# A change to a kernel

A Trainium2 kernel in raw Bass. Each change is traced through the code before it is run; then its result is given, and at the end why.

## The inputs

From the reference program:

~~~python
D_MODEL = 1024
BATCH = 1
SEQ = 1024
DEPTH = 1
CTX_LEN = 256
GRID_W = 64
N_MIXERS = 4
GROUP_WIDTH = D_MODEL // N_MIXERS
HEAD_DIM = 64
N_HEADS = GROUP_WIDTH // HEAD_DIM
CHUNK = 64
CONV_K = 3
GLA_GATE_RANK = 16
GLA_GATE_NORM = 16.0
RWKV_DECAY_RANK = 32
RWKV_A_RANK = 32
RWKV_G_RANK = 64
RWKV_GN_EPS = 64e-5
SSM_STATE = 128
SSM_GROUPS = 2
SSM_HPG = N_HEADS // SSM_GROUPS
SSM_XBC = GROUP_WIDTH + 2 * SSM_GROUPS * SSM_STATE
N_EXPERTS = 64
TOP_K = 8
EXPERT_DIM = 256
SHARED_DIM = 256
ROUTED_SCALE = 2.5
MOE_BLOCK = 128
RMS_EPS = 1e-6
IN_SPLITS = (
    GROUP_WIDTH, GROUP_WIDTH, GROUP_WIDTH, GROUP_WIDTH, GLA_GATE_RANK, GLA_GATE_RANK,
    GROUP_WIDTH, GROUP_WIDTH, GROUP_WIDTH, RWKV_DECAY_RANK, RWKV_DECAY_RANK, RWKV_A_RANK, RWKV_G_RANK,
    GROUP_WIDTH, SSM_XBC, N_HEADS, N_HEADS,
    3 * GROUP_WIDTH, GROUP_WIDTH, N_HEADS, N_HEADS, N_HEADS, N_HEADS,
)
IN_WIDTH = sum(IN_SPLITS)
kernel_name = "hymba_style_bidir_hybrid_moe_block"
~~~

The reference program's inputs, by name, type and shape:

~~~text
x: float32 [1, 1024, 1024]
c: float32 [1, 1024]
ctx: float32 [1, 256, 1024]
c_ctx: float32 [1024]
norm1_g: float32 [1, 1024]
norm2_g: float32 [1, 1024]
w_mod: float32 [1, 1024, 6144]
b_mod: float32 [1, 6144]
w_in: float32 [1, 1024, 4056]
w_out: float32 [1, 1024, 1024]
gla_gate_w2: float32 [1, 2, 16, 256]
gla_gate_b: float32 [1, 2, 256]
gla_norm_g: float32 [1, 256]
rwkv_w_w2: float32 [1, 2, 32, 256]
rwkv_w0: float32 [1, 2, 256]
rwkv_a_w2: float32 [1, 32, 256]
rwkv_a0: float32 [1, 256]
rwkv_g_w2: float32 [1, 64, 256]
rwkv_k_k: float32 [1, 256]
rwkv_k_a: float32 [1, 256]
rwkv_r_k: float32 [1, 4, 64]
rwkv_ln_g: float32 [1, 256]
rwkv_ln_b: float32 [1, 256]
ssm_conv_w: float32 [1, 3, 3, 768]
ssm_conv_b: float32 [1, 768]
ssm_A_log: float32 [1, 2, 4]
ssm_dt_bias: float32 [1, 2, 4]
ssm_D: float32 [1, 4]
ssm_norm_g: float32 [1, 256]
dn_conv_w: float32 [1, 3, 3, 768]
dn_A_log: float32 [1, 2, 4]
dn_dt_bias: float32 [1, 2, 4]
dn_norm_g: float32 [1, 256]
router_w: float32 [1, 1024, 64]
router_bias: float32 [1, 64]
exp_w_gate: float32 [1, 64, 1024, 256]
exp_w_up: float32 [1, 64, 1024, 256]
exp_w_down: float32 [1, 64, 256, 1024]
sh_w_gate: float32 [1, 1024, 256]
sh_w_up: float32 [1, 1024, 256]
sh_w_down: float32 [1, 256, 1024]
final_norm_g: float32 [1024]
~~~

## The kernel

This version passes the check below. Parts that the changes do not touch are left out, as marked.

~~~python
import concourse.bass as bass
from concourse import mybir
from contextlib import ExitStack
F32 = mybir.dt.float32
I32 = mybir.dt.int32
U32 = mybir.dt.uint32
ALU = mybir.AluOpType
ACT = mybir.ActivationFunctionType
AX = mybir.AxisListType
P = 128
D = 1024
KC = D // P
SEQ, CTX = 1024, 256
# ... lines 14 to 17 left out
NH, HD = 4, 64
# ... lines 19 to 22 left out
NE, TOPK, ED = 64, 8, 256
# ... lines 24 to 35 left out
class Carve:
    def __init__(self, arena, at):
        self.arena, self.at = arena, at
    def take(self, *shape):
# ... lines 40 to 47 left out
        elif len(shape) == 3:
            view = view.rearrange("p (a b c) -> p a b c", a=shape[0], b=shape[1])
        elif len(shape) == 4:
# ... lines 51 to 97 left out
def constants(nc, k, pool, made, ident_made):
# ... lines 99 to 101 left out
    for buf, value in todo:
        nc.gpsimd.memset(buf, value).then_inc(made, 1)
        n += 1
    pool.wait_ge(made, n)
    nc.gpsimd.affine_select(out=k.ident, in_=k.ident, compare_op=ALU.not_equal, fill=1.0, base=0,
                            pattern=[[-1, P]], channel_multiplier=1).then_inc(ident_made, 1)
    for buf, op, base, cm, step, fill in (
            (k.ge, ALU.is_ge, 0, -1, 1, 0.0), (k.gt, ALU.is_gt, 0, -1, 1, 0.0),
            (k.le, ALU.is_ge, 0, 1, -1, 0.0), (k.lt, ALU.is_gt, 0, 1, -1, 0.0)):
        nc.gpsimd.affine_select(out=buf, in_=buf, compare_op=op, fill=fill, base=base,
                                pattern=[[step, P]], channel_multiplier=cm).then_inc(made, 1)
        n += 1
    for b in (16, 32, 64):
        v = k.blk[b].rearrange("p (n b) -> p n b", b=b)
        nc.gpsimd.affine_select(out=v, in_=v, compare_op=ALU.is_ge, fill=0.0, base=0,
                                pattern=[[-b, P // b], [0, b]], channel_multiplier=1).then_inc(made, 1)
        n += 1
        pool.wait_ge(made, n)
        nc.gpsimd.affine_select(out=v, in_=v, compare_op=ALU.is_ge, fill=0.0, base=b - 1,
                                pattern=[[b, P // b], [0, b]], channel_multiplier=-1).then_inc(made, 1)
        n += 1
    pool.wait_ge(made, n)
    TT = nc.gpsimd.tensor_tensor
    TT(k.lvl[32], k.blk[32], k.blk[16], ALU.subtract).then_inc(made, 1)
    TT(k.lvl[64], k.blk[64], k.blk[32], ALU.subtract).then_inc(made, 1)
    TT(k.lvl[128], k.ones, k.blk[64], ALU.subtract).then_inc(made, 1)
    for d in range(2):
        incl = k.incl[d]
        TT(k.glamask[d], incl, k.blk[64], ALU.mult).then_inc(made, 1)
        TT(k.dmask[d], k.strict[d], k.blk[16], ALU.mult).then_inc(made, 1)
        TT(k.dmaskT[d], k.strictT[d], k.blk[16], ALU.mult).then_inc(made, 1)
        nc.gpsimd.tensor_scalar(k.cap[d], incl, -1.0, BIG, ALU.add, ALU.mult).then_inc(made, 1)
        nc.gpsimd.tensor_scalar(k.floor[d], k.strict[d], -1.0, -BIG, ALU.add, ALU.mult).then_inc(made, 1)
        n += 5
    n += 3
    pool.wait_ge(made, n)
    for d in range(2):
        nc.gpsimd.tensor_scalar(k.glacum[d], k.glamask[d], 1.0 / 16.0, None, ALU.mult).then_inc(made, 1)
        n += 1
    pool.wait_ge(made, n)
def front(nc, k, ctx, cr, x, ctx_in, c, c_ctx, w_mod, b_mod, norm1_g):
    sem = lambda n: ctx.semaphore(n)
    made, ident_made, zeroed = sem("constants_made"), sem("identity_made"), sem("vectors_zeroed")
# ... lines 145 to 147 left out
    sq, xn_ready, turned, out = (sem("squares_summed"), sem("xn_ready"), sem("x_turned"),
# ... lines 149 to 151 left out
    W = cr.take(2, KC, D)
    X = cr.take(NT, D)
    R = cr.take(512)
# ... lines 155 to 165 left out
    with nc.Block() as block:
        @block.gpsimd
        def _(pool):
            nc.gpsimd.memset(sc, 0.0).then_inc(zeroed, 1)
            constants(nc, k, pool, made, ident_made)
# ... lines 171 to 183 left out
        def _(act):
# ... lines 185 to 193 left out
            for g, (j, a, b) in enumerate(groups):
                for c_ in range(KC // 2):
                    act.wait_ge(turned, g * KC + c_ + 1)
# ... lines 197 to 200 left out
        def _(pe):
# ... lines 202 to 214 left out
            for g, (j, a, b) in enumerate(groups):
# ... lines 216 to 218 left out
                for c_ in range(KC):
# ... lines 220 to 224 left out
                    last.then_inc(turned, 1)
        @block.vector
        def _(dve):
# ... lines 228 to 251 left out
            for g, (j, a, b) in enumerate(groups):
                for c_ in range(KC // 2, KC):
                    dve.wait_ge(turned, g * KC + c_ + 1)
# ... lines 255 to 260 left out
class LateModulation:
# ... lines 262 to 295 left out
    def leave(self, act):
        act.wait_ge(self.used, KC)
        self.nc.scalar.copy(self.R, self.k.ps[0][:, :]).then_inc(self.rows_out, 1)
def gla(nc, k, ctx, cr, w_in, gate_w2, gate_b, norm_g, y_dram, c, w_mod, b_mod, norm2_g):
# ... lines 300 to 310 left out
    S, SM, tmp, tmp2 = cr.take(2, 2, 2 * HD), cr.take(2, 2, HD), cr.take(2, 2, HD), cr.take(2, 2, HD)
    glT, W2 = cr.take(TOK), cr.take(2 * GW)
    CH, DS = cr.take(4 * NT), cr.take(2 * GW)
    WG, low_end = cr.take(KC, 32), cr.at
    W = W0, cr.take(KC, 2 * GW)
# ... lines 316 to 318 left out
    SQ, GS, Y = (post.take(XT, GW) for _ in range(3))
# ... lines 320 to 329 left out
    turned, vec_in = sem("mod_columns"), sem("mod_vectors_loaded")
# ... lines 331 to 345 left out
    score, update, masked, state, result, result_out, vch = (sem("scores"), sem("updates"), sem("masked"), sem("state"),
                                                             sem("result"), sem("result_out"), sem("dve_chain"))
# ... lines 348 to 356 left out
    def product(p):
        g, t = p // NT, p % NT
        width = 2 * GW if t >= CT else GW
        at = GW if (g == 0 and t < CT) else 0
        return g, t, slice(at, at + width), slice(g * 2 * GW + at, g * 2 * GW + at + width), width
    with nc.Block() as block:
# ... lines 363 to 385 left out
        def _(pe):
# ... lines 387 to 421 left out
            for p in range(NPROD):
                g, t, ws, _to, width = product(p)
# ... lines 424 to 435 left out
                elif p < NT + NT // 2:
                    for n in range(2):
                        chunk_sums(2 * (p - NT) + n)
                elif p == NT + NT // 2:
# ... lines 440 to 449 left out
            def turn(i, d):
                pe.wait_ge(scaled, 2 * i + d + 1)
                for n in range(4):
                    last = nc.tensor.transpose(pt[d][:, n * P:(n + 1) * P], QK[:, i % 2, d, n * P:(n + 1) * P],
                                               k.ident)
                last.then_inc(qk_turned, 1)
# ... lines 456 to 493 left out
            for i in range(NT):
# ... lines 495 to 501 left out
                for d in range(2):
                    if live(i + 1):
                        turn(i + 1, d)
# ... lines 505 to 507 left out
        def _(act):
# ... lines 509 to 515 left out
            for p in range(NPROD):
                _g, t, _ws, to, width = product(p)
                if p % 2 == 0:
                    act.wait_ge(done, p + 1)
                    nc.scalar.copy(QKVG[:, t, to], k.ps[p % 4][:, 0:width]).then_inc(out[0], 1)
# ... lines 521 to 537 left out
            for i in range(NT):
                if i + 2 < NT:
                    exponents(i + 2)
                if live(i + 1):
                    for d in range(2):
                        act.wait_ge(qk_turned, 2 * (i + 1 - CT) + d + 1)
                        turned = pt[d].rearrange("p (n m) -> p n m", n=4)
                        to = QT[:, (i + 1) % 2, d].rearrange("p (h m) -> p h m", h=NH)
                        nc.scalar.copy(KT[:, (i + 1) % 2, d].rearrange("p (n m) -> p n m", n=2), turned[:, 2:4])
                        nc.scalar.copy(to[0:HD, 0::2], turned[0:HD, 0:2])
                        nc.scalar.copy(to[HD:P, 1::2], turned[HD:P, 0:2]).then_inc(turned_out, 1)
        @block.vector
        def _(dve):
# ... lines 551 to 572 left out
            for p in range(NPROD):
                _g, t, _ws, to, width = product(p)
# ... lines 575 to 629 left out
    with nc.Block() as block:
# ... lines 631 to 643 left out
        def _(pe):
# ... lines 645 to 648 left out
            last.then_inc(turned, 1)
# ... lines 650 to 655 left out
        def _(dve):
# ... lines 657 to 668 left out
            dve.wait_ge(turned, 1)
# ... lines 670 to 677 left out
def mamba(nc, k, ctx, cr, w_in, conv_w, conv_b, a_log, dt_bias, d_skip, norm_g, y_dram, c, w_mod, b_mod):
    sem = lambda n: ctx.semaphore("ssm_" + n)
    C = cr.take(6, TOK)
    T = cr.take(NT, 4 * P)
# ... lines 682 to 684 left out
    U = cr.take(6, TOK)
    DTT, ID4, WDT = cr.take(TOK), cr.take(2 * NH), cr.take(KC, 32)
    W = [cr.take(KC, 384), cr.take(KC, 384)]
# ... lines 688 to 709 left out
    with nc.Block() as block:
# ... lines 711 to 725 left out
        def _(pe):
# ... lines 727 to 733 left out
            def turn(t):
                if t == 0:
                    pe.wait_ge(csilu, 4)
                    pe.wait_ge(taps_out, 1)
                    pe.wait_ge(v_ready, 1)
                if t >= 4:
                    pe.wait_ge(t_out, t - 3)
                for m in range(4):
                    last = nc.tensor.transpose(k.ps[4 + t % 4][:, m * P:(m + 1) * P], C[:, m, t * P:(t + 1) * P], k.ident)
                last.then_inc(tr, 1)
            for p, (m, (a, w)) in enumerate(mains):
# ... lines 745 to 774 left out
                for t in (2 * (p - TURN_AT), 2 * (p - TURN_AT) + 1):
                    if 0 <= t < NT:
                        turn(t)
        @block.scalar
        def _(act):
            def leave(lo, hi):
                for p in range(lo, hi):
                    m, (a, w) = mains[p]
                    act.wait_ge(done, p + 1)
                    if m < 6:
                        nc.scalar.copy(U[:, m, a:a + w], k.ps[p % 4][:, 0:w]).then_inc(out, 1)
                    else:
                        nc.scalar.copy(Z[:, a // P - CT, :], k.ps[p % 4][:, 0:GW]).then_inc(out, 1)
                    for t in (2 * (p - 1 - TURN_AT), 2 * (p - 1 - TURN_AT) + 1):
                        if 0 <= t < NT:
                            act.wait_ge(tr, t + 1)
                            nc.scalar.copy(T[:, t], k.ps[4 + t % 4][:, :]).then_inc(t_out, 1)
# ... lines 792 to 797 left out
            for n, (a, w) in enumerate(blocks):
                act.wait_ge(dt_done, n + 1)
                nc.scalar.copy(DTT[:, a:a + w], k.ps[4 + n][:, 0:w]).then_inc(dtt_out, 1)
# ... lines 801 to 850 left out
    S, tmp, tmp2 = cr.take(2, GW), cr.take(2, GW), cr.take(2, GW)
# ... lines 852 to 854 left out
    SEL = cr.take(2, P)
# ... lines 856 to 865 left out
    with nc.Block() as block:
# ... lines 867 to 881 left out
        def _(pe):
# ... lines 883 to 901 left out
            def products(i, d):
# ... lines 903 to 918 left out
                if i + 1 < NT:
                    for g in range(2):
                        c = slice(GW + g * P, GW + (g + 1) * P)
                        last = nc.tensor.matmul(k.ps[4 + d][:, c], T[:, t, c], XE[:, i % 2, d, g * P:(g + 1) * P],
# ... lines 923 to 932 left out
        def _(act):
            def decays(i):
                if i >= 2:
                    act.wait_ge(closed, step(i - 2, 1))
                for d in range(2):
                    t = tile(i, d)
                    for h in range(NH):
                        c = slice(h * HD, (h + 1) * HD)
                        last = nc.scalar.activation(XD[:, i % 2, d, c], T[:, t, c], ACT.Identity,
# ... lines 942 to 996 left out
                    capped(i + 1, 0)
                close(i, 0)
                if i + 1 < NT:
                    capped(i + 1, 1)
                    if live(i + 1):
                        mix(i + 1, 0)
                close(i, 1)
                if live(i + 1):
                    mix(i + 1, 1)
    cr = Carve(cr.arena, top)
    par_in, silu, ready, written, vch2 = (sem("post_loaded"), sem("post_silu"), sem("post_ready"), sem("post_written"),
                                          sem("post_chain"))
    gain, dsk = cr.take(GW), cr.take(NH)
    Y, SQ, GS = (cr.take(XT, GW) for _ in range(3))
    ss, rs, rt = (cr.take(XT * 2) for _ in range(3))
    with nc.Block() as block:
        @block.sync
        def _(sp):
            sp.dma_start(gain, norm_g[0:1, :].to_broadcast([P, GW])).then_inc(par_in, 16)
            sp.dma_start(dsk, d_skip[0:1, :].to_broadcast([P, NH])).then_inc(par_in, 16)
            late.load(sp, 5, KC)
            sp.wait_ge(ready, 1)
            write_out(sp, Y, y_dram, 1, written)
        @block.scalar
        def _(act):
            late.silu(act)
            nc.scalar.activation(GS, Z, ACT.Silu).then_inc(silu, 1)
            late.leave(act)
        @block.tensor
        def _(pe):
            late.products(pe, lambda w, h: w[:, h * 512:(h + 1) * 512])
            pe.wait_ge(picks, 4)
            pe.wait_ge(late.rows_out, 1)
            for n in range(2):
                r = slice(64 * n, 64 * n + 64)
                for h in range(2):
                    last = nc.tensor.matmul(k.ps[1 + 2 * n + h][:, :], SEL[r, h], late.R[r, :], start=True, stop=True)
            last.then_inc(spread, 1)
        @block.vector
        def _(dve):
            chain = Chain(dve, vch2)
            dve.wait_ge(par_in, 32)
            for h in range(NH):
                c = slice(h * HD, (h + 1) * HD)
                last = nc.vector.scalar_tensor_tensor(Y[:, :, c], T[:, CT:, c], dsk[:, h:h + 1], O[:, 0, :, c],
                                                      ALU.mult, ALU.add)
            chain(last)
            chain(nc.vector.tensor_tensor(Y, Y, O[:, 1], ALU.add))
            dve.wait_ge(silu, 1)
            chain(nc.vector.tensor_tensor(Y, Y, GS, ALU.mult))
            chain(nc.vector.tensor_tensor(SQ, Y, Y, ALU.mult))
            groups = lambda b: b.rearrange("p t (g n) -> p (t g) n", g=2)
            chain(nc.vector.tensor_reduce(ss, groups(SQ), AX.X, ALU.add))
            chain(nc.vector.tensor_scalar(ss, ss, 1.0 / P, RMS_EPS, ALU.mult, ALU.add))
            rsqrt(nc, chain, ss, rs, rt)
            chain(nc.vector.tensor_tensor(groups(Y), groups(Y), over(rs, P), ALU.mult))
            nc.vector.tensor_tensor(Y, Y, each(gain, XT), ALU.mult).then_inc(ready, 1)
            dve.wait_ge(gates_b, 32)
            dve.wait_ge(spread, 1)
            for n in range(2):
                for h in range(2):
                    g = k.gate[n][:, h * 512:(h + 1) * 512]
                    nc.vector.tensor_tensor(g, g, k.ps[1 + 2 * n + h][:, :], ALU.add)
def half(n):
    return slice(HD * n, HD * n + HD)
def chunk(step, d):
    return step if d == 0 else (2 * CT - 1 - step if step < 2 * CT else 2 * NT + 2 * CT - 1 - step)
class Halves:
    def __init__(self, nc, k, cr):
        self.strict, self.causal = cr.take(2, HD), cr.take(2, HD)
        self.b16, self.l32, self.l64, self.ident = (cr.take(HD) for _ in range(4))
    def build(self, nc, k, chain):
        for a in range(2):
            r = half(a)
            for d in range(2):
                nc.vector.tensor_scalar(self.strict[r, d], k.strict[d][r, r], -1.0, BIG, ALU.add, ALU.mult)
                nc.vector.tensor_copy(self.causal[r, d], k.cap[d][r, r])
            nc.vector.tensor_copy(self.b16[r], k.blk[16][r, r])
            nc.vector.tensor_copy(self.l32[r], k.lvl[32][r, r])
            nc.vector.tensor_copy(self.l64[r], k.lvl[64][r, r])
# ... lines 1077 to 1087 stand in the diff
        self.M, self.N, self.X, self.T = (cr.take(8, HD) for _ in range(4))
        self.pe_s, self.act_s, self.dve_s = sem("inv_products"), sem("inv_act_copies"), sem("inv_dve_results")
    def pe_done(self, eng, p, what):
        eng.wait_ge(self.pe_s, p * self.NPE + self.PE_AT[what])
    def act_done(self, eng, p, what):
        eng.wait_ge(self.act_s, p * self.NACT + self.ACT_AT[what])
    def dve_done(self, eng, p, what):
        eng.wait_ge(self.dve_s, p * self.NDVE + self.DVE_AT[what])
    def product(self, bank, lhsT, rhs):
        for x in range(8):
            for a in range(2):
                r = half(a)
# ... lines 1100 to 1124 stand in the diff
            self.dve_done(pe, p, "y8")
            self.product(1, N32, Y)
        elif k == 6:
            self.act_done(pe, p, "t32")
            self.dve_done(pe, p, "y8_turned")
            self.product(2, self.X, self.T)
        elif k == 7:
            self.dve_done(pe, p, "y32")
            self.product(1, N64, Y)
        elif k == 8:
            self.act_done(pe, p, "t64")
# ... lines 1136 to 1148 stand in the diff
        turn = lambda dst, src: self.nc.vector.transpose(flat(dst), flat(src)).then_inc(self.dve_s, 1)
        def add(made, before):
            self.pe_done(dve, p, made)
            self.dve_done(dve, p, before)
            self.nc.vector.tensor_tensor(Y, Y, self.banks[2].rearrange("p (x j) -> p x j", x=8),
                                         ALU.add).then_inc(self.dve_s, 1)
        if k == 0:
            turn(self.M, self.N0[:, p % 2])
# ... lines 1157 to 1169 stand in the diff
            add("y8", "y4")
        elif k == 5:
            self.dve_done(dve, p, "y8")
            turn(self.X, Y)
        elif k == 6:
            add("y32", "y8")
            self.dve_done(dve, p, "y32")
            turn(self.X, Y)
        elif k == 8:
            add("y64", "y32")
def convolved(nc, chain, U, C, WC, cts, n_ct, lo):
    grid = lambda buf, ct: buf[:, ct, CTX:].rearrange("p (r c) -> p r c", c=GRID)
    for ct in cts:
        last = nc.vector.tensor_scalar(C[:, ct, lo:], U[:, ct, lo:], WC[:, 4 * n_ct + ct:4 * n_ct + ct + 1], None, ALU.mult)
    chain(last)
    for tap in (0, 1, 2, 3, 5, 6, 7, 8):
        dr, dc = tap // 3 - 1, tap % 3 - 1
        r0, r1 = max(0, -dr), ROWS - max(0, dr)
        c0, c1 = max(0, -dc), GRID - max(0, dc)
        for ct in cts:
            w = WC[:, tap * n_ct + ct:tap * n_ct + ct + 1]
            o = grid(C, ct)[:, r0:r1, c0:c1]
            last = nc.vector.scalar_tensor_tensor(o, grid(U, ct)[:, r0 + dr:r1 + dr, c0 + dc:c1 + dc], w, o,
                                                  ALU.mult, ALU.add)
            if dr == 0 and lo == 0:
                a, b = max(0, -dc), CTX - max(0, dc)
                o = C[:, ct, a:b]
                last = nc.vector.scalar_tensor_tensor(o, U[:, ct, a + dc:b + dc], w, o, ALU.mult, ALU.add)
        if tap < 8:
            chain(last)
    return last
NCH = 2 * NT
def deltanet(nc, k, ctx, cr, w_in, conv_w, a_log, dt_bias, norm_g, yT_dram):
    sem = lambda n: ctx.semaphore("dn_" + n)
    hv = heads
    H = Halves(nc, k, cr)
    C, ZT = cr.take(6, TOK), cr.take(2, TOK)
    TKV = cr.take(NCH, 4, HD)
    BETA, G, TOT, LK, LQ = cr.take(NCH, 2, 2), cr.take(NCH, 2, 2), cr.take(NCH, 2, 2), cr.take(NCH, 2), cr.take(NCH, 2)
    A1, B, Q, CA, CQ, CK, GL = (cr.take(NCH, 2, 2) for _ in range(7))
    keep = cr.at
    U = cr.take(6, TOK)
    SQ = U
    BAT, ID4, WBA = cr.take(TOK), cr.take(16), cr.take(KC, 32)
    W = [cr.take(KC, 384), cr.take(KC, 384)]
    TAPS = 54
    WR, WC = cr.take(P), cr.take(TAPS)
    RAW, V, SG, SU, SW, SL = (cr.take(NCH, 4, 2) for _ in range(6))
    GC, SS = cr.take(NCH, 2, 2), cr.take(2, NCH, 2)
    par, bias, al = cr.take(2, 2 * NH), cr.take(2, 2), cr.take(2, 2)
    view = w_in[0].rearrange("(p c) n -> p c n", c=KC)
    ba_in, qk_in, kv_in, z_in, taps_in, par_in = (sem("ba_w_loaded"), [sem(f"qk_w_{c}_loaded") for c in range(KC // 2)],
                                                  sem("kv_w_loaded"), sem("z_w_loaded"), sem("taps_loaded"),
                                                  sem("rates_loaded"))
    pad, id4, ba_done, bat_out, qk_used, done, out = (sem("ba_w_padded"), sem("stacked_identity"), sem("ba_done"),
                                                      sem("ba_out"), sem("qk_w_used"), sem("product_done"),
                                                      sem("product_out"))
    taps_turned, taps_out, acc, silu, ach, vch = (sem("taps_turned"), sem("taps_out"), sem("conv_sum_done"),
                                                  sem("conv_silu_done"), sem("rates_act_chain"), sem("rates_chain"))
    sq, small, grams = sem("squares"), sem("gates_turned"), sem("norms_summed")
    raw, u_rdy, e_rdy, w_rdy, l_rdy, gc_rdy, cum, cum_out, cols, tr = (
        sem("gates_raw"), sem("abs_ready"), sem("exp_ready"), sem("one_plus_ready"), sem("ln_ready"),
        sem("decays_ready"), sem("cumulated"), sem("cumulated_out"), sem("columns_ready"), sem("chunks_turned"))
    t_out = [sem("chunks_out_by_act"), sem("chunks_out_by_dve")]
    eal, lnk = sem("exp_a"), sem("norm_logs")
    blocks = [(0, 512), (512, 512), (1024, 256)]
    late = [(CTX, 512), (CTX + 512, 512)]
    mains = [(m, span) for m in range(8) for span in (blocks if 2 <= m < 6 else late)]
    ends = [max(p for p, (m, _s) in enumerate(mains) if m <= 2 * pair + 1) + 1 for pair in range(3)]
    RAW_AT, TAPS_AT, CUM_AT, Q_AT, K_AT, TURN_AT = 0, 1, 3, 10, 14, 17
    with nc.Block() as block:
        @block.sync
        def _(sp):
            sp.wait_ge(pad, 1)
            sp.dma_start(WBA[:, :, 0:16], view[:, :, D_BA:D_BA + 16]).then_inc(ba_in, 16)
            for c in range(KC // 2):
                cs = slice(2 * c, 2 * c + 2)
                sp.dma_start(W[0][:, cs], view[:, cs, D_QKV:D_QKV + 384]).then_inc(qk_in[c], 16)
            sp.dma_start(WR[0:TAPS, :], conv_w.rearrange("a kh kw (ct p) -> (a kh kw ct) p", p=P)).then_inc(taps_in, 16)
            sp.dma_start(par[:, 0], dt_bias.rearrange("a d h -> a (d h)").to_broadcast([P, 2 * NH])).then_inc(par_in, 16)
# ... lines 1250 to 1254 left out
        def _(pe):
# ... lines 1256 to 1262 left out
            def norms(pair):
                pe.wait_ge(sq, pair + 1)
                for m in (2 * pair, 2 * pair + 1):
                    for n in range(NCH):
                        src = SQ[:, m, n * HD:(n + 1) * HD] if pair == 1 or n * HD >= CTX else SQ[:, m, CTX:CTX + HD]
                        for a in range(2):
                            at = (pair * NCH + n) * 2 + m % 2
                            last = nc.tensor.matmul(k.ps[7][half(a), at:at + 1], src[half(a)], k.ones[half(a), 0:1],
# ... lines 1271 to 1345 left out
        def _(act):
            chain = Chain(act, ach)
            def leave(lo, hi):
                for p in range(lo, hi):
                    m, (a, w) = mains[p]
                    act.wait_ge(done, p + 1)
                    dst = U[:, m, a:a + w] if m < 6 else ZT[:, m - 6, a:a + w]
                    nc.scalar.copy(dst, k.ps[p % 4][:, 0:w]).then_inc(out, 1)
# ... lines 1354 to 1363 left out
            for n, (a, w) in enumerate(blocks):
                act.wait_ge(ba_done, n + 1)
                nc.scalar.copy(BAT[:, a:a + w], k.ps[4 + n][:, 0:w]).then_inc(bat_out, 1)
# ... lines 1367 to 1387 left out
            for n in (0, 2, 4):
                act.wait_ge(tr, n + 1)
                nc.scalar.copy(*turned_to(n)).then_inc(t_out[0], 1)
            leave(len(mains) - 1, len(mains))
            gated(2)
            for n in (6, 8):
                act.wait_ge(tr, n + 1)
                nc.scalar.copy(*turned_to(n)).then_inc(t_out[0], 1)
# ... lines 1396 to 1469 left out
    S, t1, t2, RHS, UU, TQ = (cr.take(4, HD) for _ in range(6))
# ... lines 1471 to 1483 left out
    with nc.Block() as block:
        @block.tensor
        def _(pe):
# ... lines 1487 to 1540 left out
            def solve(p, u):
                s = 2 * p + u
                if u == 0:
                    inv.dve_done(pe, p, "y64")
# ... lines 1545 to 1580 left out
        def _(pool):
            TT = nc.gpsimd.tensor_tensor
            def terms(dst, cols, masks, p, done):
                for d in range(2):
                    for u in range(2):
                        c = chunk(2 * p + u, d)
                        x = d * 4 + u * 2
                        last = TT(dst[:, x:x + 2], over(cols[:, c, d], HD), each(masks[:, d], 2), ALU.add)
                last.then_inc(done, 1)
            def gram_k(p):
# ... lines 1591 to 1593 left out
                if p >= 2:
                    inv.pe_done(pool, p - 2, "t64")
                pool.wait_ge(n_rdy, p + 1)
                TT(inv.N0[:, p % 2], NF, each(H.b16, 8), ALU.mult)
# ... lines 1598 to 1617 left out
        def _(act):
# ... lines 1619 to 1626 left out
            def solve(p, u):
                s = 2 * p + u
                act.wait_ge(us, s + 1)
                nc.scalar.copy(UU.rearrange("p x j -> p (x j)"), b_u[:, 0:GW]).then_inc(uu, 1)
# ... lines 1631 to 1633 left out
        def _(dve):
# ... lines 1635 to 1655 left out
            def scaled(dst, src, cols, s):
                for d in range(2):
                    last = TT(dst[:, 2 * d:2 * d + 2], src[:, 2 * d:2 * d + 2], over(cols[:, chunk(s, d), d], HD),
# ... lines 1659 to 1719 left out
def turned_out(nc, k, ctx, cr, name, O, GZ, norm_g, yT_dram):
    sem = lambda n: ctx.semaphore(name + "_post_" + n)
    gain_in, ready, tr, yr, written, vch = (sem("gain_loaded"), sem("normed"), sem("turned"), sem("y_ready"),
                                            sem("written"), sem("chain"))
    gain = cr.take(2)
    SQ, ON = cr.take(2 * XT, 2, HD), cr.take(2 * XT, 2, HD)
# ... lines 1726 to 1767 left out
def rwkv(nc, k, ctx, cr, low, w_in, w_w2, w0, a_w2, a0, g_w2, k_k, k_a, r_k, ln_g, ln_b, yT_dram, w_out, WO):
# ... lines 1769 to 1772 left out
    SIG = cr.take(4, TOK)
    CUM = cr.take(4, TOK)
    W = [Carve(cr.arena, cr.at - 4 * TOK).take(KC, 384)]
# ... lines 1776 to 1781 left out
    KZ, KB, TV = cr.take(2, TOK), cr.take(2, TOK), cr.take(NCH, 2, HD)
# ... lines 1783 to 1788 left out
    SQ = cr.take(2, TOK)
    R, K, V = RKV[:, 0:2], RKV[:, 2:4], RKV[:, 4:6]
# ... lines 1791 to 1806 left out
    bank = lambda p: k.ps[(p + 3) % 4]
    K_DONE, V_DONE, GATED = 6, 12, 9
    SQUARES, NORMS, ROOTS, TURNS = 7, 9, 10, 12
    with nc.Block() as block:
        @block.sync
        def _(sp):
# ... lines 1813 to 1822 left out
            for g in range(6):
                src = w0[0:1, g // 2] if g < 4 else a0
                sp.dma_start(bias[:, g:g + 1], src[0:1, (g % 2) * P:(g % 2 + 1) * P].rearrange("a p -> p a")).then_inc(
# ... lines 1826 to 1906 left out
        def _(act):
# ... lines 1908 to 1914 left out
            for p, (m, to, (a, w)) in enumerate(mains):
                act.wait_ge(done, p + 1)
                nc.scalar.copy(RKV[:, to, a:a + w], bank(p)[:, 0:w]).then_inc(out, 1)
                for n in (2 * p, 2 * p + 1):
                    if n < len(jobs):
                        (g, b), (ja, jw) = jobs[n], blocks[jobs[n][1]]
                        act.wait_ge(mm, n + 1)
                        dst = SIG[:, g, ja:ja + jw] if g < 4 else KB[:, g - 4, ja:ja + jw]
                        nc.scalar.activation(dst, k.ps[4 + n % 4][:, 0:jw], ACT.Sigmoid,
# ... lines 1924 to 1940 left out
                for n in (2 * (p - TURNS - 1), 2 * (p - TURNS - 1) + 1):
                    if 0 <= n < 4:
                        act.wait_ge(tr, n + 1)
                        nc.scalar.copy(TV[:, 4 * n:4 * n + 4], k.ps[6 + n % 2][:, :].rearrange(
                            "p (c q j) -> p c q j", c=4, q=2)).then_inc(tv_out, 1)
            act.wait_ge(tr, 5)
            nc.scalar.copy(TV[:, 16:20], k.ps[6][:, :].rearrange("p (c q j) -> p c q j", c=4, q=2)).then_inc(tv_out, 1)
# ... lines 1948 to 2004 left out
    S, t1 = (lo.take(4, HD) for _ in range(2))
# ... lines 2006 to 2013 left out
    t_ps, tb, rs, rhs, us, uu, outs, moved, o_done, och = (
        sem("turned"), sem("turned_out"), sem("right_sides"), sem("right_sides_out"), sem("u_ready"), sem("u_copied"),
# ... lines 2016 to 2025 left out
    with nc.Block() as block:
        @block.tensor
        def _(pe):
# ... lines 2029 to 2047 left out
            def gram_t(p):
# ... lines 2049 to 2051 left out
                for src, bank in ((BS, b_a), (KS, b_b)):
                    for x in range(8):
                        for a in range(2):
                            r = half(a)
                            last = nc.tensor.matmul(bank[r, x * HD:(x + 1) * HD], src[r, x], H.ident[r], start=True,
# ... lines 2057 to 2090 left out
            def solve(p, u):
                s = 2 * p + u
                if u == 0:
                    inv.dve_done(pe, p, "y64")
# ... lines 2095 to 2127 left out
        def _(pool):
            def gram_k(p):
                if p >= 2:
                    inv.pe_done(pool, p - 2, "t64")
                pool.wait_ge(n_rdy, p + 1)
                TT = nc.gpsimd.tensor_tensor
                TT(inv.N0[:, p % 2], NF, each(H.b16, 8), ALU.mult)
# ... lines 2135 to 2138 left out
        def _(act):
            def prepare(p):
                if p >= 1:
                    act.wait_ge(ready, p)
                for d in range(2):
                    t = toks(p, d)
                    src = lambda b: b[:, 2 * d:2 * d + 2, t]
                    nc.scalar.activation(wide(E[:, 0], d), src(EXC), ACT.Exp, scale=DECAY)
                    nc.scalar.activation(wide(E[:, 1], d), src(INC), ACT.Exp, scale=-DECAY)
                    last = nc.scalar.activation(wide(E[:, 2], d), src(INC), ACT.Exp, scale=DECAY)
                last.then_inc(expd, 1)
            def gram_t(p):
                act.wait_ge(t_ps, p + 1)
                nc.scalar.copy(TB[:, p % 2], x8(b_a[:, :]))
                nc.scalar.copy(TK[:, p % 2], x8(b_b[:, :])).then_inc(tb, 1)
            def right(p, u):
                s = 2 * p + u
                act.wait_ge(rs, s + 1)
                nc.scalar.copy(RHS.rearrange("p x j -> p (x j)"), b_u[:, 0:GW]).then_inc(rhs, 1)
            def solve(p, u):
                s = 2 * p + u
                act.wait_ge(us, s + 1)
                nc.scalar.copy(UU.rearrange("p x j -> p (x j)"), b_u[:, GW:]).then_inc(uu, 1)
            weave_wide(PAIRS, lambda stage, p: inv.scalar(act, stage, p), prepare, None, None, gram_t, right, solve, None)
        @block.vector
        def _(dve):
# ... lines 2165 to 2179 left out
            def masked(dst, bank, mask):
                dxj = lambda b: b.rearrange("p (d x) j -> p d x j", d=2)
                return TT(dxj(dst), dxj(x8(bank[:, :])), mask.unsqueeze(2).to_broadcast([P, 2, 4, HD]), ALU.mult)
# ... lines 2183 to 2220 left out
    SQ, ON = cr.take(2 * XT, 2, HD), cr.take(2 * XT, 2, HD)
    mu, ms, rs_, rt = (cr.take(2 * XT * 2) for _ in range(4))
    RK, YT = cr.take(2, SEQ), cr.take(2, SEQ)
# ... lines 2224 to 2233 left out
    with nc.Block() as block:
# ... lines 2235 to 2246 left out
        def _(act):
            for n in range(4):
                q, c = quarter(n)
                act.wait_ge(gate, n + 1)
                nc.scalar.copy(GT[:, q, c], k.ps[n % 2][:, :]).then_inc(g_out, 1)
# ... lines 2252 to 2310 left out
def weave_wide(pairs, inv, prepare, gram_k, gram_q, gram_t, right, solve, result):
# ... lines 2312 to 2314 left out
    for p in range(-1, pairs + 1):
        for what, arg in order:
# ... lines 2317 to 2321 left out
            elif what is inv:
                if 0 <= p < pairs:
                    what(arg, p)
            elif p >= 1:
                what(p - 1, arg)
def mixed_out(nc, k, ctx, cr, x, W, y_dram, yT_dram, xn_dram, X1, HT):
# ... lines 2328 to 2343 left out
    with nc.Block() as block:
# ... lines 2345 to 2367 left out
        def _(pe):
            def turn(t):
                pe.wait_ge(y_in[t % 2], 16 * (t // 2 + 1))
                if t >= 1:
                    pe.wait_ge(ya, t)
                    pe.wait_ge(yd, t)
                for c in range(KY):
                    last = nc.tensor.transpose(ps[c // 2][:, (c % 2) * P:(c % 2 + 1) * P],
                                               Y[:, t % 2, c * P:(c + 1) * P], k.ident)
                last.then_inc(yt, 1)
            turn(0)
            for t in range(XT + 1):
                if t + 1 < XT:
                    turn(t + 1)
# ... lines 2382 to 2406 left out
        def _(act):
            def turned(t):
# ... lines 2409 to 2411 left out
                nc.scalar.copy(YT[:, t % 2, 0:256], ps[0][:, 0:256]).then_inc(ya, 1)
            turned(0)
            for t in range(XT + 1):
                if t + 1 < XT:
                    turned(t + 1)
# ... lines 2417 to 2429 left out
        def _(dve):
            chain = Chain(dve, vch)
            def turned(t):
# ... lines 2433 to 2436 left out
            turned(0)
            for t in range(XT + 1):
                if t + 1 < XT:
                    turned(t + 1)
# ... lines 2441 to 2462 left out
def shared_and_route(nc, k, ctx, cr, HT, router_w, router_b, wg, wu, wd, X1, base_dram, DST, WK, TAB, LAST,
# ... lines 2464 to 2476 left out
    T = cr.take(2, 512)
# ... lines 2478 to 2481 left out
    M, W, RK, DS, R, SEL, RNK, TOT = (cr.take(XT, NE) for _ in range(8))
# ... lines 2483 to 2493 left out
    flat = lambda b: b.rearrange("p t e -> p (t e)")
    kc = lambda w: w.rearrange("(p c) n -> p c n", c=KC)
    ps = k.ps
    with nc.Block() as block:
# ... lines 2498 to 2518 left out
        def _(pe):
# ... lines 2520 to 2540 left out
            nc.tensor.matmul(ps[5][:, :], k.gt, flat(M), start=True, stop=True)
            nc.tensor.matmul(ps[6][:, :], k.ones, flat(M), start=True, stop=True).then_inc(cum, 1)
# ... lines 2543 to 2571 left out
        def _(act):
# ... lines 2573 to 2578 left out
            nc.scalar.copy(LT[:, 0], ps[5][:, :]).then_inc(turned_in, 1)
            act.wait_ge(half_lg, 2)
            nc.scalar.copy(LT[:, 1], ps[6][:, :]).then_inc(turned_in, 1)
# ... lines 2582 to 2592 left out
        def _(dve):
# ... lines 2594 to 2621 left out
            TT(M, RK, SB, ALU.not_equal).then_inc(m_ready, 1)
            dve.wait_ge(m_ready, 1)
            for t in range(XT):
                last = nc.vector.tensor_tensor_scan(R[:, t], ONE, M[:, t], 0.0, ALU.mult, ALU.add)
            chain(last)
            chain(TT(R, R, M, ALU.mult))
            dve.wait_ge(cum, 1)
            nc.vector.tensor_copy(flat(RNK), ps[5][:, :])
            chain(nc.vector.tensor_copy(flat(TOT), ps[6][:, :]))
# ... lines 2631 to 2657 left out
            chain(TT(W, SC, M, ALU.mult))
# ... lines 2659 to 2695 left out
            for n in range(2 * XT):
# ... lines 2697 to 2700 left out
                TT(T[:, n % 2], ps[1 + n % 4][:, :], k.gate[1][:, c], ALU.mult).then_inc(out, 1)
                dve.wait_ge(out, n + 1)
                TT(X1[:, n // 2, c], X1[:, n // 2, c], T[:, n % 2], ALU.add).then_inc(base, 1)
# ... lines 2704 to 2706 left out
        self.half = t + off // 2 if off // 2 else t
# ... lines 2708 to 2711 left out
def experts(nc, k, ctx, cr, wg, wu, wd, xn_dram, y_dram, TAB, END, IDX):
# ... lines 2713 to 2718 left out
    turned, xa, xd, half_up, up, sil = (sem("rows_turned"), sem("xT_by_act"), sem("xT_by_dve"), sem("half_up_done"),
# ... lines 2720 to 2753 left out
    with nc.Block() as block:
# ... lines 2755 to 2842 left out
        def _(pe):
            def turn(b, n=1):
                hold(pe, g_in[b.q], b.half * 16 + 16)
                if n:
                    hold(pe, xa, b.n)
                    hold(pe, xd, b.n)
                for c in range(KC):
                    last = nc.tensor.transpose(ps[c // 4][:, (c % 4) * P:(c % 4 + 1) * P], G[:, b.q, c::KC], k.ident)
                last.then_inc(turned, 1)
            def hidden(b):
# ... lines 2853 to 2858 left out
                W = WGU[:, slot, :, :, :].rearrange("p a g c n -> p (a g) c n")
# ... lines 2860 to 2879 left out
            def widen(b):
# ... lines 2881 to 2886 left out
                W = WD[:, slot, :, :].rearrange("p a f n -> p (a f) n")
# ... lines 2888 to 2900 left out
            def step(b0, b1, b3):
# ... lines 2902 to 2904 left out
                if b3 is not None:
                    turn(b3)
            turn(Turn.at(0), 0)
            turn(Turn.at(1))
            hidden(Turn.at(0))
            fold(Turn.at(0))
            turn(Turn.at(2))
# ... lines 2912 to 2918 left out
        def _(act):
            def flat_half(b):
                hold(act, turned, b.n + 1)
# ... lines 2922 to 2928 left out
            def store(b):
                hold(act, dn, b.n + 2)
                hold(act, st[b.q], b.half * 16 + 16)
                nc.scalar.copy(YB[:, b.q, 0:512], ps[6][:, :]).then_inc(ya, 1)
# ... lines 2933 to 2935 left out
            def fold(b):
                hold(act, ht, b.n + 1)
                nc.scalar.copy(HT[:, b.q], ps[4][:, 0:2 * P].rearrange("p (f n) -> p f n", f=2)).then_inc(hto, 1)
            def low(b, n=1):
# ... lines 2940 to 2943 left out
                nc.scalar.copy(copy_of(2, LOW), part_of(slot, LOW)).then_inc(lo_a, 1)
                return slot
            def high(b, slot, n=1):
                if n:
                    hold(act, up, b.n + 1)
                nc.scalar.copy(copy_of(2, HIGH), part_of(slot, HIGH)).then_inc(hi_a, 1)
# ... lines 2950 to 2976 left out
        def _(dve):
            def flat_half(b):
                hold(dve, turned, b.n + 1)
# ... lines 2980 to 3218 left out
~~~

## The check

Each version is built for the chip and then run in the instruction-level simulator with its race detector on. The run must end, and the outputs must be finite and agree with the reference within bounds. A version can fail by a data race, a semaphore race, a deadlock, NaN or inf, wrong values, a read of memory that it has not written, or a refusal by the build. The simulator fills memory that was never written with NaN and refuses most reads of bytes that still belong to an earlier tile.

## Change 1, to the kernel above

~~~diff
--- before.py
+++ after.py
@@ -1077,11 +1077,12 @@
             last = nc.vector.tensor_copy(self.ident[r], k.ident[r, r])
             chain(last)
 class Solve:
-    NPE, NACT, NDVE = 10, 5, 11
-    PE_AT = {"square": 1, "y2": 2, "fourth": 3, "y4": 4, "eighth": 5, "y8": 6, "t32": 7, "y32": 8, "t64": 9, "y64": 10}
-    ACT_AT = {"square": 1, "fourth": 2, "eighth": 3, "t32": 4, "t64": 5}
-    DVE_AT = {"turned": 1, "y1": 2, "square_turned": 3, "y2": 4, "fourth_turned": 5, "y4": 6, "y8": 7, "y8_turned": 8,
-              "y32": 9, "y32_turned": 10, "y64": 11}
+    NPE, NACT, NDVE = 13, 8, 13
+    PE_AT = {"square0": 1, "square1": 2, "y2": 3, "fourth0": 4, "fourth1": 5, "y4": 6, "eighth0": 7, "eighth1": 8,
+             "y8": 9, "t32": 10, "y32": 11, "t64": 12, "y64": 13}
+    ACT_AT = {"square0": 1, "square1": 2, "fourth0": 3, "fourth1": 4, "eighth0": 5, "eighth1": 6, "t32": 7, "t64": 8}
+    DVE_AT = {"turned": 1, "y1": 2, "square0_turned": 3, "square1_turned": 4, "y2": 5, "fourth0_turned": 6,
+              "fourth1_turned": 7, "y4": 8, "y8": 9, "y8_turned": 10, "y32": 11, "y32_turned": 12, "y64": 13}
     def __init__(self, nc, sem, cr, consts, banks):
         self.nc, self.c, self.banks = nc, consts, banks
         self.N0, self.N32, self.N64, self.Y = (cr.take(2, 8, HD) for _ in range(4))
@@ -1100,25 +1101,35 @@
                 last = self.nc.tensor.matmul(self.banks[bank][r, x * HD:(x + 1) * HD], lhsT[r, x], rhs[r, x],
                                              start=True, stop=True)
         last.then_inc(self.pe_s, 1)
+    def squared(self, n, lhsT, rhs):
+        for x in range(4 * n, 4 * n + 4):
+            for a in range(2):
+                r = half(a)
+                last = self.nc.tensor.matmul(self.banks[n][r, (x - 4 * n) * HD:(x - 4 * n + 1) * HD], lhsT[r, x],
+                                             rhs[r, x], start=True, stop=True)
+        last.then_inc(self.pe_s, 1)
     def tensor(self, pe, k, p):
         N0, N32, N64, Y = (b[:, p % 2] for b in (self.N0, self.N32, self.N64, self.Y))
         if k == 1:
             self.dve_done(pe, p, "turned")
-            self.product(0, self.M, N0)
+            for n in range(2):
+                self.squared(n, self.M, N0)
         elif k == 2:
-            self.act_done(pe, p, "square")
+            self.act_done(pe, p, "square1")
             self.dve_done(pe, p, "y1")
             self.product(2, self.N, Y)
-            self.dve_done(pe, p, "square_turned")
-            self.product(0, self.M, self.N)
+            for n in range(2):
+                self.dve_done(pe, p, f"square{n}_turned")
+                self.squared(n, self.M, self.N)
         elif k == 3:
-            self.act_done(pe, p, "fourth")
+            self.act_done(pe, p, "fourth1")
             self.dve_done(pe, p, "y2")
             self.product(2, self.N, Y)
-            self.dve_done(pe, p, "fourth_turned")
-            self.product(0, self.M, self.N)
+            for n in range(2):
+                self.dve_done(pe, p, f"fourth{n}_turned")
+                self.squared(n, self.M, self.N)
         elif k == 4:
-            self.act_done(pe, p, "eighth")
+            self.act_done(pe, p, "eighth1")
             self.dve_done(pe, p, "y4")
             self.product(2, self.N, Y)
         elif k == 5:
@@ -1136,13 +1147,15 @@
             self.dve_done(pe, p, "y32_turned")
             self.product(2, self.X, self.T)
     def scalar(self, act, k, p):
-        made = {1: "square", 2: "fourth", 3: "eighth", 5: "t32", 7: "t64"}
-        if k not in made:
-            return
-        self.pe_done(act, p, made[k])
         b = [bank[:, :].rearrange("p (x j) -> p x j", x=8) for bank in self.banks]
-        dst, src = (self.N, b[0]) if k <= 3 else (self.T, b[1])
-        self.nc.scalar.copy(dst, src).then_inc(self.act_s, 1)
+        if k in (1, 2, 3):
+            power = ("square", "fourth", "eighth")[k - 1]
+            for n in range(2):
+                self.pe_done(act, p, f"{power}{n}")
+                self.nc.scalar.copy(self.N[:, 4 * n:4 * n + 4], b[n][:, 0:4]).then_inc(self.act_s, 1)
+        elif k in (5, 7):
+            self.pe_done(act, p, "t32" if k == 5 else "t64")
+            self.nc.scalar.copy(self.T, b[1]).then_inc(self.act_s, 1)
     def vector(self, dve, k, p):
         Y = self.Y[:, p % 2]
         flat = lambda b: b.rearrange("p x j -> p (x j)")
@@ -1157,13 +1170,15 @@
             self.dve_done(dve, p, "turned")
             self.nc.vector.tensor_tensor(Y, self.M, each(self.c.ident, 8), ALU.add).then_inc(self.dve_s, 1)
         elif k == 1:
-            self.act_done(dve, p, "square")
             self.dve_done(dve, p, "y1")
-            turn(self.M, self.N)
+            for n in range(2):
+                self.act_done(dve, p, f"square{n}")
+                turn(self.M[:, 4 * n:4 * n + 4], self.N[:, 4 * n:4 * n + 4])
         elif k == 2:
             add("y2", "y1")
-            self.act_done(dve, p, "fourth")
-            turn(self.M, self.N)
+            for n in range(2):
+                self.act_done(dve, p, f"fourth{n}")
+                turn(self.M[:, 4 * n:4 * n + 4], self.N[:, 4 * n:4 * n + 4])
         elif k == 3:
             add("y4", "y2")
         elif k == 4:
~~~

### Trace

Step 1. The diff, hunk by hunk.
- Hunk 1: new totals `NPE, NACT, NDVE = 13, 8, 13` and new name tables. `square`, `fourth`, `eighth` become pairs with 0 or 1; the turned squares likewise.
- Hunk 2: new `squared(n, lhsT, rhs)` writes `banks[n]`, columns 0 to 255, for x in 4n to 4n+3. `tensor` calls it twice at k = 1, 2, 3. So `banks[1]` gets a new use at k = 1 to 3.
- Hunk 3: `scalar` copies two halves of `self.N` out of banks 0 and 1 at k = 1, 2, 3. t32 and t64 still come from bank 1.
- Hunk 4: `vector` turns `self.M` in halves at k = 1 and 2.
No buffer is added, so no space sum is due.

Step 2. Do the PE counts match the increments? k=1 gives square0 (1), square1 (2). k=2 issues `self.product(2, self.N, Y)` first: y2 = 3, then fourth0 = 4, fourth1 = 5. k=3: y4 = 6, eighth0 = 7, eighth1 = 8. k=4: y8 = 9. k=5 to 8: t32 10, y32 11, t64 12, y64 13. Sum 13 equals `NPE`. For p=0 the last value is 13, and p=1 waits for 14 at square0; for p=5, square0 is 66.

Step 3. ACT: two copies each at k = 1, 2, 3 make 6, then t32 7, t64 8, equal to `NACT`. DVE: k=0 turned 1, y1 2; k=1 3 and 4; k=2 y2 5, then 6 and 7; k=3 y4 8; k=4 y8 9; k=5 y8_turned 10; k=6 y32 11 and turned 12; k=8 y64 13. `NDVE` is 13. All three tables agree with emission order.

Step 4. Are the indices right? For n=1, x=4 writes `banks[1][r, 0:64]` and x=7 writes columns 192:256. ACT reads `b[n][:, 0:4]`, the same 256 columns viewed as 4 by 64, into `self.N[:, 4:8]`. Shapes are [128,4,64] on both sides. Every column read was written by that call, with `start=True`, and nothing accumulates across matmuls, so clearing written-bits of a bank loses no partial sum. The Trainium skill's PSUM page gives the zero region as bank by quadrant; the two halves a=0 and a=1 write different quadrants, each product complete in one matmul.

Step 5. Does a half turn mean the same as the whole one? The VectorE transpose works on independent 32×32 blocks, as the skill's VectorE page states. A slice of 4 x-blocks is 256 columns, eight 32-wide blocks per row group, so the block grid is cut on a block boundary. `flat` over `self.M[:, 4:8]` merges contiguous dimensions. Data in these stages descend from `N0`, masked by `H.b16`, so 16-blocks stay inside 32-blocks. Operands are SBUF F32 from partition 0. Values agree with the former turn.

Step 6. Is `M` overwritten while PE still reads it? At k=1 DVE waits for y1 (the reader of M on its own queue), then `act_done(dve, p, "square0")`. That copy waited for PE square0, so PE has finished reading M[:,0:4]. PE may be in square1, which reads only x=4 to 7 of M and N0. The write is to 0:4: disjoint. For n=1 the wait on square1 covers M[:,4:8]. At k=2 fourth0 and fourth1 play the same part.

Step 7. Is `N` overwritten under a reader? At k=2 ACT waits fourth0 (pe 4 for p=0) and writes N[:,0:4]. Readers of the old value: y2 product (pe 3), squared(0) (pe 4), and the DVE turn square0_turned, for which PE waited before squared(0). squared(1) may be running, but it reads N[:,4:8]. The copy of N[:,4:8] waits pe 5, behind square1_turned. At k=3 the pattern repeats with fourth0_turned and fourth1_turned; y4 is pe 6, before eighth0. Across p: the copy at k=1 of p=1 waits pe 14, beyond y8 of p=0 at 9, and beyond every DVE turn of p=0 through PE's wait for turned (dve 14). Closed by these waits.

Step 8. Does bank 0 or bank 1 collide within `Solve`? PE at k=2 waits `square1`, act 2, which follows act 1, so both banks are read out before squared writes them again. At k=3 `fourth1` does this. While ACT reads bank 0 for fourth0, PE writes bank 1, another bank. While ACT reads bank 1 for fourth1, PE next wants bank 2 and waits for fourth1 anyway. At k=5 product(1, N32, Y) fills bank 1: PE waited `eighth1` at k=4, the last reader. At k=7, t64 goes into bank 1; PE had `t32` at k=6.

Step 9. The new crossing is k=1 of the next p: squared(1) writes bank 1, last read by the t64 copy of p-1. PE waited `self.act_done(pe, p, "t64")` at k=8 of p-1. `weave_wide` calls `what(arg, p)` for the same p through its whole order, so stages of two pairs do not mix. For p=1 the wait passed is act 8. Ordered.

Step 10. Bank 2: y2 overwrites y64's or y1-era contents only after DVE adds; y4 waits y2, y8 waits y4, y32 follows the wait on y8_turned. At k=2 of p=1, PE waits y1, dve 15, beyond y64 of p=0 at 13. Unchanged in kind.

Step 11. Can the queues block each other? Within `Solve`, stage k of each engine needs only PE stage k, its own earlier results or DVE/ACT results of stages up to k-1, except the chain PE k → ACT k → DVE k. In k=2, PE needs both square turns, which DVE issues at k=1 before it asks for y2. DVE then asks for fourth0, whose PE source needs only square0_turned. No cycle.

Step 12. Who outside uses the names or the bank? Printed outside waits are `"y64"` and `"t64"`; both names exist, and pool's `inv.pe_done(pool, p - 2, "t64")` now means 12, still after square1's read of N0. Which PSUM banks are handed to `Solve`, and whether `banks[1]` also serves a Gram or state product woven between k=1 and k=4, stands in left-out lines. Separate names `b_a`, `b_b`, `b_u` show other work, but no printed line places it in the Solve banks.

Step 13. Weighing. Counts, slices, waits and bank hand-overs all close. The riskiest new access is squared(1) into bank 1 at k=1, closed against t64 of the previous pair by `self.act_done(pe, p, "t64")`. The remaining doubt is hidden sharing of that bank, or a hidden old name. The forecast is a pass.

Verdict before the run: it passes the check (chance of passing: 84 in 100).

### Result

The version passed the check. It also gave the right result on a Trainium2 chip.

## Why change 1 passed

A near version failed with a data race:

~~~text
PsumBankConflict: PSUM bank conflict (core 0): DVE READ(bank0) and the earlier Activation READ(bank0) both use PSUM bank 0, partitions 0-31, and nothing orders them: the earlier instruction is Activation instruction #430 and engine DVE is only synchronized with Activation instructions through #429.
Prior Instruction I-7994 : ACT TensorCopy wait:S[dn_inv_products]>=1 out=[dt.float32@arena_set+40880:[[52800, 128], [1, 512]]] in=[dt.float32@bank0_set:[[512, 128], [1, 512]]]  update:S[dn_inv_act_copies]++1
[cut]
~~~

From that version to this one (the hunks that bear on the fault; 2 others are left out):

~~~diff
--- before.py
+++ after.py
@@ -1137,17 +1148,17 @@
             self.product(2, self.X, self.T)
     def scalar(self, act, k, p):
-        made = {1: "square", 2: "fourth", 3: "eighth", 5: "t32", 7: "t64"}
-        if k not in made:
-            return
-        self.pe_done(act, p, made[k])
         b = [bank[:, :].rearrange("p (x j) -> p x j", x=8) for bank in self.banks]
-        dst, src = (self.N, b[0]) if k <= 3 else (self.T, b[1])
-        self.nc.scalar.copy(dst, src).then_inc(self.act_s, 1)
+        if k in (1, 2, 3):
+            power = ("square", "fourth", "eighth")[k - 1]
+            for n in range(2):
+                self.pe_done(act, p, f"{power}{n}")
+                self.nc.scalar.copy(self.N[:, 4 * n:4 * n + 4], b[n][:, 0:4]).then_inc(self.act_s, 1)
+        elif k in (5, 7):
+            self.pe_done(act, p, "t32" if k == 5 else "t64")
+            self.nc.scalar.copy(self.T, b[1]).then_inc(self.act_s, 1)
     def vector(self, dve, k, p):
         Y = self.Y[:, p % 2]
         flat = lambda b: b.rearrange("p x j -> p (x j)")
         turn = lambda dst, src: self.nc.vector.transpose(flat(dst), flat(src)).then_inc(self.dve_s, 1)
-        def lifted(dst):
-            self.nc.vector.transpose(flat(dst), self.banks[0][:, :]).then_inc(self.dve_s, 1)
         def add(made, before):
             self.pe_done(dve, p, made)
@@ -1160,11 +1171,13 @@
             self.nc.vector.tensor_tensor(Y, self.M, each(self.c.ident, 8), ALU.add).then_inc(self.dve_s, 1)
         elif k == 1:
-            self.pe_done(dve, p, "square")
             self.dve_done(dve, p, "y1")
-            lifted(self.M)
+            for n in range(2):
+                self.act_done(dve, p, f"square{n}")
+                turn(self.M[:, 4 * n:4 * n + 4], self.N[:, 4 * n:4 * n + 4])
         elif k == 2:
             add("y2", "y1")
-            self.pe_done(dve, p, "fourth")
-            lifted(self.M)
+            for n in range(2):
+                self.act_done(dve, p, f"fourth{n}")
+                turn(self.M[:, 4 * n:4 * n + 4], self.N[:, 4 * n:4 * n + 4])
         elif k == 3:
             add("y4", "y2")
~~~

The easiest place to break is the hand-over of each square from PSUM to two engines. ScalarE copies `b[n][:, 0:4]` into `self.N`. VectorE must then turn the same square into `self.M`. Here `self.act_done(dve, p, f"square{n}")`, and likewise `fourth{n}`, stands before `turn(self.M[:, 4 * n:4 * n + 4], self.N[:, 4 * n:4 * n + 4])`, so VectorE reads finished SBUF bytes and never touches banks 0 or 1.

The near version waited there for PE with `self.pe_done(dve, p, "square")` and for its own `y1`, but not for the ACT copy, and let `lifted` read `self.banks[0]`. Its message names the ACT copy I-7994, which waits for `dn_inv_products` at 1 and reads all 512 columns of bank 0. VectorE is synchronized only through Activation #429, not #430. The blamed DVE read is likely the `lifted(self.M)` at k = 1 of pair 0, as its own id is cut.

The rule comes from the message and the PSUM page: two engines on one bank and quadrant must be ordered, even when both only read.

The new use of bank 1 holds too. PE waits for `square1`, `fourth1` and `eighth1` before that bank is rewritten, and for `t64` before the next pair. While ScalarE reads bank 0, PE may write bank 1, but those are separate banks.

The trace in hindsight. The forecast was right. Steps 8 and 9 decided it, with steps 6 and 7 for the SBUF halves. Recounted, the totals are 13, 8 and 13; square0 of p=1 is 14, its y1 is 15, and t64 of p=0 is act 8, as written. Step 12 rested on left-out lines: whether other work uses Solve's banks between k=1 and k=4, and whether an old name survives. The result settles that neither breaks this kernel in the check, and the chip run gave right values. The trace closed PE against ACT on the banks and showed DVE waiting for each ACT copy that it turns, but never said outright that DVE keeps off banks 0 and 1.

To carry over. When a PSUM product is split over two banks and feeds two engines, check for each half that the second engine reads the SBUF copy behind the copier's semaphore, or is ordered against the copier's bank read, and that PE's wait before rewriting covers the last copy.
